# A change to a kernel

A Trainium2 kernel in Tile. Each change is traced through the code before it is run; then its result is given, and at the end why.

## The inputs

From the reference program:

~~~python
D_MODEL = 1024
BATCH = 1
SEQ = 256
DEPTH = 2
DEC_BATCH = 8
DEC_SEQ = 1
PAST_LEN = 256
PAGE_SIZE = 128
HEAD_DIM = 64
MIX_WIDTH = D_MODEL
A_HEADS = (MIX_WIDTH // 2) // HEAD_DIM
A_WIDTH = A_HEADS * HEAD_DIM
B_WIDTH = MIX_WIDTH - A_WIDTH
B_GROUPS = 4
B_GROUP_DIM = B_WIDTH // B_GROUPS
CHUNK = 128
MOBA_BLOCK = 256
MOBA_TOPK = 3
ROPE_THETA = 500000.0
ROPE_DIMS = HEAD_DIM // 4
C_HEADS = (MIX_WIDTH // 2) // HEAD_DIM
C_WIDTH = C_HEADS * HEAD_DIM
D_WIDTH = MIX_WIDTH - C_WIDTH
POOL_WINDOWS = (2, 4, 8, 16)
POOL_GROUPS = len(POOL_WINDOWS)
POOL_GROUP_DIM = D_WIDTH // POOL_GROUPS
POOL_STATE = max(POOL_WINDOWS) - 1
Q_BLOCK = 128
D_FF = ((8 * D_MODEL // 3 + 255) // 256) * 256
CONV_W = 3
EPS = 1e-6
kernel_name = "moba_gmlp_stickbreaking_pool_convffn_step"
~~~

The reference program's inputs, by name, type and shape:

~~~text
x_prompt: float32 [1, 256, 1024]
x_sample: float32 [8, 1, 1024]
cache_l0_kv: float32 [20, 128, 2, 8, 64]
cache_l1_kv: float32 [20, 128, 2, 8, 64]
page_table: int32 [8, 2]
state_l1_pool: float32 [8, 15, 512]
state_ffn_conv: float32 [2, 8, 2, 2816]
l0_norm: float32 [1024]
l0_w_in: float32 [1024, 2560]
l0_sgu_gain: float32 [512]
l0_sgu_w: float32 [4, 128, 128]
l0_sgu_b: float32 [4, 128]
l0_w_out: float32 [1024, 1024]
l1_norm: float32 [1024]
l1_w_in: float32 [1024, 2048]
l1_pool_w: float32 [4, 128, 128]
l1_pool_scale: float32 [512]
l1_w_out: float32 [1024, 1024]
ffn_norm: float32 [2, 1024]
ffn_w_gate: float32 [2, 1024, 2816]
ffn_w_up: float32 [2, 1024, 2816]
ffn_conv_w: float32 [2, 3, 2816]
ffn_conv_b: float32 [2, 2816]
ffn_w_down: float32 [2, 2816, 1024]
final_norm: float32 [1024]
~~~

## The kernel

This version passes the check below. Parts that the changes do not touch are left out, as marked.

~~~python
from contextlib import ExitStack
import numpy as np
import concourse.bass as bass
import concourse.tile as tile
from concourse import mybir
from concourse._compat import with_exitstack
F32 = mybir.dt.float32
F32R = mybir.dt.float32r
BF16 = mybir.dt.bfloat16
I32 = mybir.dt.int32
AF = mybir.ActivationFunctionType
ALU = mybir.AluOpType
AX = mybir.AxisListType
PSUM = bass.MemoryType.PSUM
P = 128
D = 1024
KD = D // P
SEQ = 256
NS = 8
T = SEQ + NS
TP = 272
WP = 144
X0 = 7
HD = 64
NH = 8
PAST = 256
PAGE = 128
NPG = PAST // PAGE
NPHYS = 20
DFF = 2816
NF = DFF // P
EPS = 1e-6
MMB = 4
KQ, MQ = 5, 6
WARM = 15
NEG = -1e30
SCALE = HD ** -0.5
POOLW = (2, 4, 8, 16)
NST = 15
def _split_order(ms, ks, group):
    half = len(ks) // 2
    out = []
    head, rest = ms[:group], ms[group:]
    for part in (ks[:half], ks[half:]):
        for m in head:
            out += [(m, k) for k in part]
    for m in rest:
        out += [(m, k) for k in ks]
    return out
# ... lines 50 to 66 left out
_PHASES = _phases()
_NB = sum(len(o) for _, o in _PHASES)
C8 = 6
_CHUNKS = [8] * C8 + [16] * ((_NB - 8 * C8) // 16)
assert sum(_CHUNKS) == _NB
_COLS = {"in0": {"q": 0, "k": 4, "v": 8, "bu": 12, "bv": 16}, "in1": {"q": 0, "k": 4, "v": 8, "u": 12}}
def _pack_weights(w_in0, w_out0, w_in1, w_out1, gate, up, down):
    def blocks(w):
        kt, mt = w.shape[0] // P, w.shape[1] // P
        return w.reshape(kt, P, mt, P).transpose(2, 0, 1, 3).reshape(mt * kt, P, P), kt
# ... lines 77 to 101 left out
_FIRST = [((0, 2), (0, 1)), ((2, 6), (1, 1)), ((6, 8), (1, 2)), ((8, 12), (2, 2)), ((12, 16), (2, 3)), ((16, 20), (3, 4)), ((20, 24), (4, 5)), ((0, 0), (5, 8))]
C1 = 3
NB1 = 8 * C1
def _first_cols(i):
    (b, e), (m, n) = _FIRST[i]
    return (KD if i == 0 else 0), (e - b) * P, (n - m) * T
def _pack_first(gain, x, chunks):
    w = np.concatenate([c.reshape(P, -1) for c in chunks[:C1]], 1)
    rows = []
    for i, ((b, e), (m, n)) in enumerate(_FIRST):
        rows.append(np.concatenate(([gain] if i == 0 else []) + [w[:, b * P:e * P], x[:, m:n].reshape(P, -1)], 1).reshape(-1))
    return np.concatenate(rows)
_VEC = {}
def _vec_layout():
    o = 0
    for n, w in (("n1", 8), ("f0", 8), ("f1", 8), ("fin", 8), ("sg", 4), ("ps", 4),
                 ("cw", 2 * 3 * NF), ("cb", 2 * NF), ("w00", 4), ("b00", 4)):
        _VEC[n] = (o, w)
        o += w
    return o
_NVEC = _vec_layout()
_CST = {}
def _consts():
    f = np.float32
    parts = []
    def add(name, a):
        full = np.zeros((P, a.shape[1]), f)
        full[: a.shape[0]] = a
        _CST[name] = (sum(x.shape[1] for x in parts), a.shape[1])
        parts.append(full)
# ... lines 132 to 136 left out
    C, S = np.ones((P, T), f), np.zeros((P, T), f)
# ... lines 138 to 142 left out
    _EDGE = np.zeros((P, 384), f)
    _EDGE[r[1:], r[1:]], _EDGE[r, 2 * P + r] = 1, 1
    _ROPE = np.ascontiguousarray(np.concatenate([C, S], 1))
    add("ident", np.eye(P, dtype=f))
    add("low", (r[None, :] >= r[:, None]).astype(f))
    g32, h32 = r // 32, r % 32
    used = (h32 < 2 * NS)[:, None]
# ... lines 150 to 152 left out
    add("icnt", np.concatenate([np.tile((f(1) / np.minimum(np.arange(16) + 1, w).astype(f))[None, :], (P, 1)) for w in POOLW], 1))
    return np.ascontiguousarray(np.concatenate(parts, 1))
_CST_ARR = _consts()
_INS = [
    ("w", ((_NB - NB1) * P * P,)), ("xw", (P * (KD + NB1 * P + KD * T),)), ("x", (P, KD * T)), ("vec", (P, _NVEC)), ("cst", _CST_ARR.shape), ("rope", (P, 2 * T)), ("edge", (P, 384)),
    ("kt0", (NPHYS, P, 512)), ("vp0", (NPHYS, P, 512)), ("kt1", (NPHYS, P, 512)), ("vp1", (NPHYS, P, 512)),
    ("cstate", (P, 2 * NF * 2 * NS)), ("pstate", (P, 4 * NS * 16)),
    ("sguw", (P, 512)), ("sgub", (P, 512)), ("poolw", (P, 512)),
]
_OUTS = [
    ("y", (P, 2 * D + KD * NS)), ("k0", (P, 4, T)), ("v0", (P, 4, T)), ("bvn", (P, 4, NS)),
    ("k1", (P, 4, T)), ("v1", (P, 4, T)), ("poolp", (P, 4, NST)), ("pools", (P, 4, NS, 16)),
    ("cv0", (P, NF, 10)), ("cv1", (P, NF, 10)), ("cs0", (P, NF, NS)), ("cs1", (P, NF, NS)),
]
@with_exitstack
def tile_decoder_step(ctx: ExitStack, tc: tile.TileContext, a):
    nc = tc.nc
    v, s, g = nc.vector, nc.scalar, nc.gpsimd
    fixed = [False]
    class TensorE:
        @staticmethod
        def keep(i):
            return tc.keep_in_program_order(i) if fixed[0] else i
        def matmul(self, *x, **k):
            return self.keep(nc.tensor.matmul(*x, **k))
        def transpose(self, *x, **k):
            return self.keep(nc.tensor.transpose(*x, **k))
    pe = TensorE()
    con = ctx.enter_context(tc.tile_pool(name="con", bufs=1))
    rawp = ctx.enter_context(tc.tile_pool(name="rawp", bufs=3))
    wsh = ctx.enter_context(tc.tile_pool(name="wsh", bufs=4))
    gap1 = ctx.enter_context(tc.tile_pool(name="gap1", bufs=1))
    wsl = ctx.enter_context(tc.tile_pool(name="wsl", bufs=4))
    gap2 = ctx.enter_context(tc.tile_pool(name="gap2", bufs=1))
    up = ctx.enter_context(tc.tile_pool(name="up", bufs=24))
    pp = ctx.enter_context(tc.tile_pool(name="pp", bufs=5))
    sm = ctx.enter_context(tc.tile_pool(name="sm", bufs=3))
    psm = ctx.enter_context(tc.tile_pool(name="psm", bufs=MMB, space=PSUM))
    psa = ctx.enter_context(tc.tile_pool(name="psa", bufs=8 - MMB, space=PSUM))
    def f4(name, shape=(P, 4, T), dt=F32):
        return up.tile(list(shape), dt, tag="u", name=name)
    def mv(name):
        return [f4(f"{name}_{x}", (P, 4, TP), F32R)[:, :, X0:X0 + T] for x in "hl"]
    def hl(tiles, k):
        return tiles[k // 4][0][:, k % 4, :], tiles[k // 4][1][:, k % 4, :]
    def at(name):
        return psa.tile([P, 512], F32, tag="at", name=name)
    X = con.tile([P, KD, T], F32, name="X")
    VEC = con.tile([P, _NVEC], F32, name="VEC")
    CST = con.tile([P, _CST_ARR.shape[1]], F32, name="CST")
    PT = con.tile([1, NS * NPG], I32, name="PT")
    CSTATE = con.tile([P, 2, 2, NF, NS], F32, name="CSTATE")
    C0 = con.tile([P, 2, NF, NS], F32, name="C0")
    PALL = con.tile([P, 4, NS, 16], F32, name="PALL")
    def mmb(name):
        return psm.tile([P, 512], F32, tag="mm", name=name)
    def vec(n):
        o, w = _VEC[n]
        return VEC[:, o:o + w]
    def cst(n):
        o, w = _CST[n]
        return CST[:, o:o + w]
    chunk_of, off = {}, 0
    coff = []
    for ci, c in enumerate(_CHUNKS):
        coff.append(off)
        for t in range(off // 8, (off + c) // 8):
            chunk_of[t] = ci
        off += c
    NT = _NB // 8
    raws, splits = {}, {}
    def late(dst, src):
        tc.keep_in_program_order(nc.sync.dma_start(dst, src))
    gap1.tile([P, 48], F32, name="gap1")
    gap2.tile([P, 8], F32, name="gap2")
    def wtiles(tt):
        return [p.tile([P, 8, WP], F32R, tag=f"w{x}", name=f"w{x}{tt}")[:, :, :P] for p, x in ((wsh, "h"), (wsl, "l"))]
    def by_block(w):
        return w.rearrange("p (b c) -> p b c", c=P)
    def raw(ci):
        if ci not in raws:
            n = _CHUNKS[ci] * P
            r = f4(f"raw{ci}", (P, n)) if ci < C8 else rawp.tile([P, n], F32, tag="raw", name=f"raw{ci}")
            o = (coff[ci] - NB1) * P * P
            raws[ci] = r
            late(r, a["w"][o:o + P * n].rearrange("(p f) -> p f", p=P))
        return raws[ci]
    LOOK = 3
    NEAR = (3, 5, 10, 12, 15)
    turned = {}
    pos = [0]
    R0 = []
    def split(t):
        if t == 2:
            raw(7)
        for tt in range(len(splits), min(t + (2 if t in NEAR else LOOK), NT - 1) + 1):
            ci = chunk_of[tt]
            for c in range(ci, min(ci + 3, len(_CHUNKS))):
                raw(c)
            o = (tt * 8 - coff[ci]) * P
            src = by_block(raws[ci][:, o:o + 8 * P])
            h, l = splits[tt] = wtiles(tt)
            i = s.activation(h, src, AF.Copy)
            if R0 and tt < 9:
                behind(i, last[0])
            if tt == 17:
                behind(i, turned["a", 3])
            if tt == 18:
                behind(i, turned["t", 3])
            i = v.tensor_tensor(l, src, h.bitcast(F32), ALU.subtract)
            if tt == 6:
                behind(i, summed)
            if tt == 13:
                behind(i, turned["k", 1])
            if tt == 18:
                behind(i, turned["bv"])
            if tt in (15, 16):
                behind(i, turned["p", 2 * tt - 29])
        return splits[t]
    spare = (4, 5, 48)
    def run(order, rhs, evac, hooks=None, ahead=None):
        hooks = sorted((hooks or {}).items())
        n = 0
        left, ps, some = {}, {}, []
        for m, k in order:
            left[m] = left.get(m, 0) + 1
        for m, k in order:
            i = pos[0]
            pos[0] += 1
            h, l = split(i // 8)
            c = i % 8
            if m not in ps:
                ps[m] = at(f"mm{i}") if i in spare else psm.tile([P, 512], F32, tag="mm", name=f"mm{i}")
                first = True
                if ahead and m[1] == KD - 2:
                    e = m[0], KD - 1
                    ps[e] = psm.tile([P, 512], F32, tag="mm", name=f"mm{i}_ahead")
                    ahead(ps[e][:, :T])
            else:
                first = False
            left[m] -= 1
            o = ps[m][:, :T]
            xh, xl = rhs(m, k)
            end = left[m] == 0
            held = bool(ahead) and m[1] == KD - 1
            three = [lambda f, o=o, w=w[:, c, :], x=x, e=e, s=held: pe.matmul(o, w, x, start=f, stop=e, skip_group_check=s)
                     for w, x, e in (((h, xh, False), (h, xl, False), (l, xh, end)) if i < 48 else ((l, xh, False), (h, xl, False), (h, xh, end)))]
            if i < MQ * KQ:
                some.append((three, first))
                if i + 1 in (2, 6, 8, 12, 16, 20, 24, 28, 30):
                    for j in range(3):
                        for f, b in some:
                            tc.keep_in_program_order(f[j](b and j == 0))
                    some.clear()
            else:
                for j, f in enumerate(three):
                    f(first and j == 0)
            if left[m] == 0:
                evac(m, o)
            n += 1
            while hooks and n >= round(8 * (hooks[0][0] + 1)):
                for f in hooks.pop(0)[1]:
                    f()
    orders = dict(_PHASES)
    regs = []
    def page_regs(n):
        for i in range(len(regs), len(regs) + n):
            regs.append(nc.sync.value_load(PT[0:1, i:i + 1], min_val=0, max_val=NPHYS - 1))
    CS = f4("ropecs", (P, 2, T))
    tc.keep_in_program_order(s.preload_act_table_set("natural_log_exp_and_others"))
    first, o = [], 0
    for i in range(len(_FIRST)):
        g_, w_, x_ = _first_cols(i)
        n = g_ + w_ + x_
        r = f4(f"xw{i}", (P, n))
        tc.keep_in_program_order(nc.sync.dma_start(r, a["xw"][o:o + P * n].rearrange("(p f) -> p f", p=P)))
        o += P * n
        first.append((r[:, :g_], r[:, g_:g_ + w_], r[:, g_ + w_:].rearrange("p (m t) -> p m t", t=T) if x_ else None))
    tc.keep_in_program_order(s.dma_start(PT, a["pt"]))
    for c in (3, 4):
        raw(c)
        page_regs(2)
    late(CS, a["rope"].rearrange("p (c t) -> p c t", c=2))
    raw(5)
    raw(6)
    page_regs(4)
    late(CST, a["cst"])
    page_regs(8)
    GAIN = first[0][0]
# ... lines 342 to 344 left out
    def busy():
        tc.keep_in_program_order(pe.matmul(pw[:1, :256], unit[0], unit[1], start=True, stop=True))
    for i in range(WARM):
        busy()
    ident = cst("ident")
    ones = con.tile([P, P], F32, name="ones")
    g.memset(ones, 1.0)
    onesr = con.tile([P, P], F32R, name="onesr")
    epst = con.tile([P, 1], F32, name="epst")
    g.memset(epst, EPS)
    def operand_tile(dst, m, src, gain, pin=False):
        h, l = dst[0][:, m % 4, :], dst[1][:, m % 4, :]
        i = s.activation(h, src, AF.Copy, scale=gain)
        j = v.scalar_tensor_tensor(l, src, gain, h.bitcast(F32), ALU.mult, ALU.subtract)
        if pin:
            tc.keep_in_program_order(i)
            tc.keep_in_program_order(j)
    class Norm:
        def __init__(self, name):
            self.name, self.acc = name, None
        def add(self, m):
            q = sm.tile([P, T], F32, tag="sq", name=f"sq_{self.name}{m}")
            s.activation(q, X[:, m, :], AF.Square)
            if self.acc is None:
                self.acc = q
            elif m == 1:
                n = sm.tile([P, T], F32, tag="acc", name=f"acc_{self.name}", bufs=2)
                g.tensor_tensor(n, self.acc, q, ALU.add)
                self.acc = n
            else:
                g.tensor_tensor(self.acc, self.acc, q, ALU.add)
        def split(self):
            self.hl = [sm.tile([P, T], F32R, tag=f"n{x}", name=f"n{x}_{self.name}", bufs=1) for x in "hl"]
            halves(*self.hl, self.acc)
        def finish(self):
            return rstd_of(self.hl, 1.0 / D, self.name, w=onesr)
    def rstd_of(parts, scale, name, pin=False, bank=None, w=None):
        p = (bank or at)(f"ns_{name}")
        for i, x in enumerate(parts):
            mm = pe.matmul(p[:, :T], ones if w is None else w, x, start=i == 0, stop=i == len(parts) - 1)
            if pin:
                tc.keep_in_program_order(mm)
        R = sm.tile([P, T], F32, tag="R", name=f"R_{name}", bufs=2)
        s.activation(R, p[:, :T], AF.Ln, bias=epst, scale=scale)
        last[0] = s.activation(R, R, AF.Exp, scale=-0.5)
        return R
    last = [None]
    def behind(i, j):
        tc.add_manual_dep(i.ins, j.ins.name, mybir.DependencyInfo(mybir.DependencyClass.NoSync, mybir.DependencyReason.DATA), reason="order")
    def halves(h, l, src):
        s.activation(h, src, AF.Copy)
        v.tensor_tensor(l, src, h.bitcast(F32), ALU.subtract)
    def page_list(cache, name):
        tiles, todo = [], []
        def load(i):
            if i % NPG == 0:
                tiles.append(f4(f"{name}_{i}", (P, NPG, 512)))
            late(tiles[i // NPG][:, i % NPG, :], cache[bass.ds(regs[i], 1), :, :].rearrange("o p f -> (o p) f"))
        return tiles, [lambda i=i: load(i) for i in range(NS * NPG)]
    def drip_of(todo, n):
        def f():
            for _ in range(min(n, len(todo))):
                todo.pop(0)()
        return f
    def sample_z(name):
        qz = f4(f"qz_{name}", (P, 4, NS, 32))
        g.memset(qz, 0.0)
        return qz
    def sample_q(qz, q4, copy):
        flat = qz.rearrange("p t s c -> p t (s c)")
        for c in range(2):
            b = 64 * c
            copy(flat[b:b + 64, :, c::34], q4[b:b + 64, :, SEQ:T])
        return qz
    def sample_score(ps, qz, kt, seqs):
        for sq in seqs:
            for t in range(4):
                pe.matmul(ps[32 * t:32 * t + 32, :PAST].rearrange("p (g k) -> p g k", g=NPG), qz[:, t, sq, :],
                          kt[sq][:, :, t * P:(t + 1) * P], start=sq == 0, stop=sq == NS - 1, skip_group_check=True)
    def to_pz(src, fn):
        for pg in range(NPG):
            w = src[:, pg * P:(pg + 1) * P].rearrange("p (t x) -> p t x", x=32)[:, :, :2 * NS].rearrange("p t (s c) -> p t s c", c=2)
            for gr in range(2):
                s.activation(PZ[:, pg, 4 * gr:4 * gr + 4, gr * NH:gr * NH + NH].rearrange("p s (t c) -> p t s c", c=2), w[:, :, 4 * gr:4 * gr + 4, :], fn)
    def sample_av(st, pz, vtiles, gr, name):
        if gr == 0:
            st["pv"] = at(f"pv_{name}")
        pv = st["pv"]
        for pg in range(NPG):
            for j in range(4):
                sq = 4 * gr + j
                pe.matmul(pv[32 * j:32 * j + 32, :], pz[:, pg, sq, :], vtiles[sq][:, pg, :],
                          start=gr == 0 and pg == 0, stop=gr == 1 and pg == NPG - 1, skip_group_check=True)
        if gr == 1:
            s.activation(st["msk"], pv, AF.Copy)
    def sample_av_of(st, pz, vtiles, gr, name):
        return lambda: sample_av(st, pz, vtiles, gr, name)
    def sample_out(msk, name):
        po = at(f"po_{name}")
        for t in range(4):
            pe.transpose(po[:, 126 * t:126 * t + P], msk[:, t * P:(t + 1) * P], ident)
        return [(64 * c, 4 * gr, po[64 * c:64 * c + 64, 8 * gr + c::32].rearrange("p (t s) -> p t s", s=4)) for gr in range(2) for c in range(2)]
    PZ = con.tile([P, NPG, NS, 32], F32, name="PZ")
    g.memset(PZ, 0.0)
    qz0 = sample_z("l0")
    def v_pair(vt, src, t, name, bank=None):
        p = (bank or at)(f"vtp_{name}{t}")
        for kb in range(2):
            pe.transpose(p[:, kb * P:(kb + 1) * P], src[:, kb * P:(kb + 1) * P], ident)
        s.activation(vt[:, :, t * P:(t + 1) * P], p[:, :2 * P].rearrange("p (b d) -> p b d", b=2), AF.Copy)
    def av(pav, vt, w0, w1, h):
        o = pav[64 * (h % 2):64 * (h % 2) + 64, :SEQ]
        o0 = o if len(w0.shape) == 2 else o.rearrange("p (c i b) -> p c i b", c=2, i=4)
        pe.matmul(o0, vt[:, 0, h * HD:(h + 1) * HD], w0, start=True, stop=False)
        pe.matmul(o[:, P:], vt[:, 1, h * HD:(h + 1) * HD], w1, start=False, stop=True)
    class Turn:
        def __init__(self, name):
            self.src, self.dst = [f4(f"{name}_{x}", (P, 4, 2, 4, 32)) for x in ("squares", "turned")]
        def squares(self, i, w):
            return v.transpose(self.src[:, :, :, i, :].rearrange("p j c b -> p c j b"), w[:, :SEQ].rearrange("p (c j b) -> p c j b", c=2, j=4))
        def move(self, ni=range(4)):
            for i in ni:
                for j in range(4):
                    late(self.dst[32 * j:32 * j + 32, i], self.src[32 * i:32 * i + 32, j])
        def of(self, i):
            return self.dst[:, :, :, i, :].rearrange("p i c b -> p c i b")
    def gelu_set():
        tc.keep_in_program_order(s.preload_act_table_set("gelu_apprx_tanh_and_others"))
    def sigmoid_set():
        tc.keep_in_program_order(s.preload_act_table_set("sigmoid_and_others"))
    def lnexp():
        tc.keep_in_program_order(s.preload_act_table_set("natural_log_exp_and_others"))
    def root_set():
        tc.keep_in_program_order(s.preload_act_table_set("sqrt_and_others"))
    class Hooks(dict):
        def at(self, n, f, *args):
            self.setdefault(n, []).append(lambda: f(*args))
    def conv_prep(l):
        cw = vec("cw")
        w = lambda i: cw[:, (l * 3 + i) * NF:(l * 3 + i + 1) * NF].unsqueeze(2).to_broadcast([P, NF, NS])
        t = sm.tile([P, NF, NS], F32, tag="cprep", name=f"cprep{l}", bufs=1)
        g.tensor_tensor(C0[:, l], CSTATE[:, l, 0], w(0), ALU.mult)
        g.tensor_tensor(t, CSTATE[:, l, 1], w(1), ALU.mult)
        g.tensor_tensor(C0[:, l], C0[:, l], t, ALU.add)
    def ffn(l, xg, nrm, down_evac, hooks=None, ahead=None):
        cw, cb = vec("cw"), vec("cb")
        wc = lambda i, j: cw[:, (l * 3 + i) * NF + j:(l * 3 + i) * NF + j + 1]
        cvo = sm.tile([P, NF, 10], F32, tag="cvo", name=f"cvo{l}", bufs=1)
        act = [mv(f"a{l}_{i}") for i in range((NF + 3) // 4)]
        half = {}
        R = None
        nrm.split()
        def norm():
            nonlocal R
            R = nrm.finish()
            gelu_set()
        def evac(m, o):
            n, j = m
            if n == "g":
                wk = f4(f"wk{l}_{j}", (P, 2, T))
                C = wk[:, 0, :]
                G = wk[:, 1, :]
# ... lines 507 to 514 left out
            else:
                wk = half.pop(j)
                C, A = wk[:, 0, :], wk[:, 1, :]
# ... lines 518 to 526 left out
    def residual(gain, name):
        xg = [mv(f"xg_{name}{i}") for i in range(2)]
        nrm = Norm(name)
        def evac(m, o):
            m = m[1]
            v.tensor_tensor(X[:, m, :], X[:, m, :], o, ALU.add)
            operand_tile(xg[m // 4], m, X[:, m, :], gain[:, m:m + 1])
            nrm.add(m)
        return xg, nrm, evac
    def final():
        nrm = Norm("fin")
        gain = vec("fin")
        keep = tc.keep_in_program_order
        parts = [slice(0, P), slice(P, T)]
        sq = sm.tile([P, T], F32, tag="R", name="sq_last", bufs=2)
        L = KD - 1
        def scaled(m):
            s.activation(X[:, m, :], X[:, m, :], AF.Copy, scale=gain[:, m:m + 1])
        def ahead(o):
            v.tensor_copy(o, X[:, L, :])
        def evac(m, o):
            m = m[1]
            if m < L:
                v.tensor_tensor(X[:, m, :], X[:, m, :], o, ALU.add)
                nrm.add(m)
                scaled(m)
                return
            for c in parts:
                keep(s.activation(sq[:, c], o[:, c], AF.Square))
            for c in parts:
                keep(v.tensor_scalar(X[:, L, c], o[:, c], gain[:, L:L + 1], None, ALU.mult))
        def rest():
            acc = nrm.acc
            p = [mmb(f"ns_fin{b}") for b in range(2)]
            Y = [f4(f"y{i}", (P, w)) for i, w in enumerate((D, D + KD * NS))]
            yt = {}
            def turn(b, *ms):
                z = (mmb if b and ms[0] in (0, 2) else at)(f"y{b}{ms[0]}")
                for i, m in enumerate(ms):
                    keep(pe.transpose(z[:, i * P:i * P + P], X[:, m, b * P:b * P + P], ident))
                    yt[b, m] = z
            def total(b, x, **k):
                keep(pe.matmul(p[b][:, 0:1], x[:, b * P:b * P + P], ones[:, 0:1], skip_group_check=True, **k))
            def spread(x, **k):
                keep(pe.matmul(p[1][:, 1:1 + NS], ones, x[:, SEQ:], skip_group_check=True, **k))
            R = [sm.tile([P, w], F32, tag=f"Rf{b}", name=f"R_fin{b}", bufs=1) for b, w in enumerate((1, 1, NS))]
            def root(b):
                keep(s.activation(R[b], (p[0][:, :1], p[1][:, :1], p[1][:, 1:1 + NS])[b], AF.Sqrt, bias=epst, scale=1.0 / D))
            def inv(b):
                keep(v.reciprocal(R[b], R[b]))
            def scale(b, m):
                y, w = Y[b][:, m * P:], 2 * P
                keep(v.tensor_scalar(y[:, :w], yt[b, m][:, :w], R[b], None, ALU.mult))
                keep(s.activation(y[:, w:2 * w], yt[b, m + 2][:, :w], AF.Copy, scale=R[b]))
            def store(b, x, y):
                keep(nc.sync.dma_start(a["y"][:, b * D + x:b * D + y], Y[b][:, x:y]))
# ... lines 583 to 607 left out
            inv(2)
            keep(g.tensor_tensor(Y[1][:, D:].rearrange("p (m s) -> p m s", s=NS), X[:, :, SEQ:T], R[2].unsqueeze(1).to_broadcast([P, KD, NS]), ALU.mult))
            scale(1, 4)
            store(1, D // 2, D + KD * NS)
        return evac, rest, ahead
    def pick(xg):
        return lambda m, k: hl(xg, k)
    def sub(ph, names):
        return [(m, k) for m, k in orders[ph] if m[0] in names]
    xg = [mv(f"xg_0{i}") for i in range(2)]
    for tt in range(C1):
        splits[tt] = wtiles(tt)
    def part(i, eng):
        (b, e), _ = _FIRST[i]
        h, l = [w[:, b % 8:b % 8 + e - b, :] for w in splits[b // 8]]
        src = by_block(first[i][1])
        tc.keep_in_program_order(s.activation(h, src, AF.Copy) if eng is s else v.tensor_copy(h, src))
        return lambda: tc.keep_in_program_order(v.tensor_tensor(l, src, h.bitcast(F32), ALU.subtract))
    keep = tc.keep_in_program_order
    def whole(tt, pieces=1):
        h, l = splits[tt] = wtiles(tt)
        ci = chunk_of[tt]
        o = (tt * 8 - coff[ci]) * P
        src = by_block(raws[ci][:, o:o + 8 * P])
        n = 8 // pieces
        for c in range(0, 8, n):
            keep(s.activation(h[:, c:c + n], src[:, c:c + n], AF.Copy))
            keep(v.tensor_tensor(l[:, c:c + n], src[:, c:c + n], h[:, c:c + n].bitcast(F32), ALU.subtract))
    def tile_by_v(m):
        xh, xl = [z[:, m, :] for z in xg[0]]
        keep(v.tensor_scalar(xh, xin[m], GAIN[:, m:m + 1], None, ALU.mult))
        keep(v.scalar_tensor_tensor(xl, xin[m], GAIN[:, m:m + 1], xh.bitcast(F32), ALU.mult, ALU.subtract))
    low = part(0, s)
    tile_by_v(0)
    low()
    part(1, s)()
    sq0 = [f4(f"sq0_{i}") for i in range(2)]
    def tile(m):
        operand_tile(xg[m // 4], m, xin[m], GAIN[:, m:m + 1], pin=True)
    def square(m):
        keep(s.activation(sq0[m // 4][:, m % 4, :], xin[m], AF.Square))
# ... lines 649 to 664 left out
    def sum0(q):
        keep(v.tensor_tensor(q[:, 0:2, :], q[:, 0:2, :], q[:, 2:4, :], ALU.add))
        keep(v.tensor_tensor(q[:, 0, :], q[:, 0, :], q[:, 1, :], ALU.add))
# ... lines 668 to 675 left out
    held = []
    def norm0():
        R = rstd_of([sq0[1][:, 0, :]], 1.0 / D, "n0", True)
        R0.append(R)
        for m, o in held:
            in0_evac(m, o)
        v.tensor_tensor(rope[:, 0, :], CS[:, 0, :], R, ALU.mult)
        v.scalar_tensor_tensor(rope[:, 2, :], CS[:, 1, :], SCALE, R, ALU.mult, ALU.mult)
        g.tensor_tensor(rope[:, 1, :], CS[:, 1, :], R, ALU.mult)
    mask0 = con.tile([P, 384], F32, name="mask0")
    g.memset(mask0, 0.0)
    def masks():
        tc.keep_in_program_order(s.activation(onesr, ones, AF.Copy))
        for b in (0, SEQ):
            tc.keep_in_program_order(s.activation(mask0[:, b + 1:b + P], cst("low")[:, :P - 1], AF.Copy, scale=NEG))
    q4, k4, v4 = f4("q4"), f4("k4"), f4("v4")
    bv4, bu4 = f4("bv4"), f4("bu4")
    shuf = [(i ^ 8) if i < 16 else i for i in range(32)]
    def in0_evac(m, o):
# ... lines 695 to 698 left out
        if n in "qk":
            d = (q4 if n == "q" else k4)[:, t, :]
            z = pp.tile([P, T], F32, tag="p", name=f"rz_{n}{t}")
# ... lines 702 to 706 left out
            v.tensor_tensor(z, z, rope[:, 2 if n == "q" else 1, :], ALU.mult)
            turned[m] = v.tensor_tensor(d, d, z, ALU.add)
        else:
            v.tensor_tensor({"v": v4, "bv": bv4, "bu": bu4}[n][:, t, :], o, R0[0], ALU.mult)
    ktiles, kload = page_list(a["kt0"], "K0")
    vtiles, vload = page_list(a["vp0"], "V0")
# ... lines 713 to 715 left out
    def heads(t):
        return [(q4[b:b + 64, t, :], k4[b:b + 64, t, :]) for b in (0, 64)]
    def s_qk(t):
        pss, hd = [at(f"S0_{2 * t + i}") for i in range(2)], heads(t)
        for ps, (qh, kh) in zip(pss, hd):
            tc.keep_in_program_order(pe.matmul(ps[:, 0:P], qh[:, 0:P], kh[:, 0:P], start=True, stop=False, skip_group_check=True))
        for ps, (qh, kh) in zip(pss, hd):
            tc.keep_in_program_order(pe.matmul(ps[:, P:384], qh[:, P:SEQ], kh[:, 0:SEQ], start=False, stop=True, skip_group_check=True))
        for i, ps in enumerate(pss):
            s_soft(2 * t + i, ps)
    def s_soft(h, ps):
        st = sm.tile([P, 4], F32, tag="st", name=f"st0_{h}")
        pr = pp.tile([P, 384], F32, tag="p", name=f"p0_{h}")
        for i, (c0, c1) in enumerate(((0, P), (P, 384))):
            v.tensor_tensor_reduce(pr[:, c0:c1], ps[:, c0:c1], mask0[:, c0:c1], -1.0, 3e38, ALU.add, ALU.min, st[:, i:i + 1])
        for i, (c0, c1) in enumerate(((0, P), (P, 384))):
            s.activation(pr[:, c0:c1], pr[:, c0:c1], AF.Exp, bias=st[:, i:i + 1], scale=-1.0, accum_out=st[:, 2 + i:3 + i])
        v.reciprocal(st[:, 2:4], st[:, 2:4])
        turned["p", h] = v.tensor_scalar(pr[:, 0:P], pr[:, 0:P], st[:, 2:3], None, ALU.mult)
        turned["a", h] = s.activation(pr[:, P:384], pr[:, P:384], AF.Copy, scale=st[:, 3:4])
        st0["p", h] = pr
    def s_squares(h):
        if h == 0:
            turn0.append(Turn("turn0"))
        turned["p", h] = turn0[0].squares(h, st0["p", h])
    def s_own():
        pt = mmb("pt0_own")
        for i in range(4):
            pe.transpose(pt[:, i * P:(i + 1) * P], st0.pop(("p", i))[:, SEQ:384], ident)
        pT = f4("pT0_own", (P, 4, P))
        turned["t", 3] = s.activation(pT, pt.rearrange("p (i q) -> p i q", q=P), AF.Copy)
        for i in range(4):
            st0["pT", i] = turn0[0].of(i), pT[:, i, :]
    turn0 = []
    def s_tr(h):
        pr = st0.pop(("p", h))
        if h % 2 == 0:
            st0["two"] = f4(f"pT0_{h // 2}", (P, 2, 384))
        pT = st0["two"][:, h % 2, :]
        st0["pT", h] = pT[:, :SEQ], pT[:, SEQ:]
        pt = at(f"pt0_{h}")
        for i in range(3):
            pe.transpose(pt[:, i * P:(i + 1) * P], pr[:, i * P:(i + 1) * P], ident)
        s.activation(pT, pt[:, :384], AF.Copy)
    def s_av(t):
        if t == 0:
            catA.extend(mv("catA0"))
        pav = at(f"pav0_{t}")
        for h in (2 * t, 2 * t + 1):
            av(pav, vt, *st0.pop(("pT", h)), h)
        halves(catA[0][:, t, :SEQ], catA[1][:, t, :SEQ], pav[:, :SEQ])
    L1 = PAST + 1
    def sm_soft():
        own = sm.tile([P, 4, 32], F32, tag="own", name="own", bufs=1)
        g.memset(own, 0.0)
        for c in range(2):
            b = 64 * c
            v.tensor_tensor(own[b:b + 64, :, c:2 * NS:2], q4[b:b + 64, :, SEQ:T], k4[b:b + 64, :, SEQ:T], ALU.mult)
        pS = st0["sc"]
        for t in range(4):
            pe.matmul(pS[32 * t:32 * t + 32, PAST:L1], own[:, t, :], ones[:, 0:1], start=True, stop=True, skip_group_check=True)
        st = sm.tile([P, 2], F32, tag="sts", name="sts", bufs=1)
        v.tensor_reduce(st[:, 0:1], pS[:, :L1], AX.X, ALU.max, negate=True)
        pr = pp.tile([P, L1], F32, tag="p", name="psamp")
        s.activation(pr, pS[:, :L1], AF.Exp, bias=st[:, 0:1], accum_out=st[:, 1:2])
        v.reciprocal(st[:, 1:2], st[:, 1:2])
        v.tensor_scalar(pr, pr, st[:, 1:2], None, ALU.mult)
        ow = sm.tile([P, 4 * NS], F32, tag="ow", name="ow", bufs=1)
        v.tensor_scalar(ow, cst("sm"), pr[:, PAST:L1], None, ALU.mult)
        st0["ps"], st0["ow"] = pr, ow
    def sm_tr():
        pr = st0["ps"]
        pP = mmb("pP")
        for pg in range(NPG):
            pe.transpose(pP[:, pg * P:(pg + 1) * P], pr[:, pg * P:(pg + 1) * P], ident)
        to_pz(pP, AF.Copy)
        pO = mmb("pO")
        pe.matmul(pO[:, :4 * NS], cst("hs"), st0["ow"], start=True, stop=True)
        ob = sm.tile([P, 4, NS], F32, tag="ob", name="ob", bufs=1)
        s.activation(ob, pO[:, :4 * NS].rearrange("p (t s) -> p t s", s=NS), AF.Copy)
        st0["ob"] = ob
        st0["msk"] = f4("msk0", (P, 512))
    def sm_out():
        osam = sm.tile([P, 4, NS], F32, tag="osam", name="osam", bufs=1)
        v.tensor_tensor(osam, st0["ob"], v4[:, :, SEQ:T], ALU.mult)
        for b, q, po in sample_out(st0["msk"], "l0"):
            o = osam[b:b + 64, :, q:q + 4]
            v.tensor_tensor(o, o, po, ALU.add)
        halves(catA[0][:, :, SEQ:T], catA[1][:, :, SEQ:T], osam)
    sguc = f4("sguc", (P, 2, 4, P))
    def sgu_load():
        late(sguc[:, 0], a["sguw"].rearrange("p (g t) -> p g t", t=P))
        late(sguc[:, 1], a["sgub"].rearrange("p (g t) -> p g t", t=P))
        g.tensor_tensor(sguc[:, 0], sguc[:, 0], cst("low").unsqueeze(1).to_broadcast([P, 4, P]), ALU.mult)
    def sum4(e, t4, name):
        acc = sm.tile([P, T], F32, tag="acc", name=name, bufs=2)
        tc.keep_in_program_order(e.tensor_tensor(acc, t4[:, 0, :], t4[:, 1, :], ALU.add))
        e.tensor_tensor(acc, acc, t4[:, 2, :], ALU.add)
        e.tensor_tensor(acc, acc, t4[:, 3, :], ALU.add)
        return acc
    SUM1, SUM2 = g, v
    def parts(x, name):
        h, l = [sm.tile([P, T], F32R, tag=f"n{e}", name=f"n{e}_{name}", bufs=1) for e in "hl"]
        s.activation(h, x, AF.Copy)
        g.tensor_tensor(l, x, h.bitcast(F32), ALU.subtract)
        return [h, l]
    def gm_first():
        i = s.preload_act_table_set("gelu_apprx_tanh_and_others")
        tc.keep_in_program_order(i)
        behind(i, last[0])
        tc.keep_in_program_order(s.activation(bv4, bv4, AF.Gelu_apprx_tanh))
        lnexp()
    def gm_mean():
        st0["acc"] = parts(sum4(SUM1, bv4, "bsum"), "bsum")
    def gm_var():
        pmu = mmb("pmu")
        for i, x in enumerate(st0["acc"]):
            pe.matmul(pmu[:, :T], onesr, x, start=i == 0, stop=i == 1)
        mu = sm.tile([P, T], F32, tag="sq", name="mu")
        s.activation(mu, pmu[:, :T], AF.Copy, scale=1.0 / 512)
        turned["bv"] = v.tensor_tensor(bv4, bv4, mu.unsqueeze(1).to_broadcast([P, 4, T]), ALU.subtract)
    def gm_square():
        sq4 = f4("sq4")
        behind(s.activation(sq4, bv4, AF.Square), turned["t", 3])
        st0["acc"] = parts(sum4(SUM2, sq4, "bsq"), "bsq")
    def gm_norm():
        Rb = rstd_of(st0["acc"], 1.0 / 512, "sgu", bank=mmb, w=onesr)
        for t in range(4):
            v.scalar_tensor_tensor(bv4[:, t, :], bv4[:, t, :], vec("sg")[:, t:t + 1], Rb, ALU.mult, ALU.mult)
        bvn = sm.tile([P, 4, NS], F32, tag="bvn", name="bvn", bufs=1)
        g.tensor_copy(bvn, bv4[:, :, SEQ:T])
        st0["bvn"] = bvn
    def gm_tr(t):
        if t == 0:
            st0["vgt"] = f4("vgt", (P, 2, 512))
            catB.extend(mv("catB0"))
        v_pair(st0["vgt"], bv4[:, t, :], t, "sgu", mmb)
    def gm_own():
        wide = lambda n: vec(n).unsqueeze(2).to_broadcast([P, 4, NS])
        bs = bv4[:, :, SEQ:T]
        g.tensor_tensor(bs, bs, wide("w00"), ALU.mult)
        g.tensor_tensor(bs, bs, wide("b00"), ALU.add)
    def gm_gate(t):
        pf = mmb(f"pf{t}")
        for c in range(2):
            pe.matmul(pf[:, c * P:(c + 1) * P], st0["vgt"][:, c, t * P:(t + 1) * P], sguc[:, 0, t, :], start=True, stop=True)
        v.tensor_tensor(bv4[:, t, :SEQ].rearrange("p (c t) -> p c t", c=2), pf[:, :SEQ].rearrange("p (c t) -> p c t", c=2),
                        sguc[:, 1, t, :].unsqueeze(1).to_broadcast([P, 2, P]), ALU.add)
        v.tensor_tensor(bu4[:, t, :], bu4[:, t, :], bv4[:, t, :], ALU.mult)
        halves(catB[0][:, t, :], catB[1][:, t, :], bu4[:, t, :])
    def gm_gelu():
        i = s.preload_act_table_set("gelu_apprx_tanh_and_others")
        tc.keep_in_program_order(i)
        behind(i, last[0])
        tc.keep_in_program_order(s.activation(bu4, bu4, AF.Gelu_apprx_tanh))
    hk = Hooks()
    fixed[0] = True
    blk = lambda b, f, *x: hk.at(b / 8 - 1, f, *x)
    def sm_q():
        st0["qz"] = sample_q(qz0, q4, lambda o, i: s.activation(o, i, AF.Copy))
    def sm_score():
        st0["sc"] = mmb("sc0")
        sample_score(st0["sc"], st0["qz"], ktiles, range(NS))
    def late_x(m):
        late(X[:, m:m + 2, :], a["x"].rearrange("p (m t) -> p m t", t=T)[:, m:m + 2, :])
    for n in range(8):
        blk(24 + 8 * n, drip_of(kload, 2))
        blk((96, 99, 112, 118, 124, 130, 136, 142)[n], drip_of(vload, 2))
    blk(143, lambda: turn0[0].move((0, 1)))
    blk(150, lambda: turn0[0].move((2, 3)))
    blk(43, norm0)
    blk(44, masks)
    blk(49, gm_first)
    blk(64, late, VEC, a["vec"])
    blk(72, sm_q)
    for t in range(4):
        blk((97, 123)[t // 2], s_qk, t)
    for h, b in enumerate((114, 114, 121, 121)):
        blk(b, s_squares, h)
    blk(122, s_own)
    blk(122, gm_square)
    for h, b in ((4, 133), (5, 133), (6, 140), (7, 140)):
        blk(b, s_tr, h)
    blk(96, sgu_load)
    blk(62, gm_mean)
    blk(120, gm_var)
    blk(123, sm_score)
    blk(123, sm_soft)
    blk(134, gm_norm)
    blk(135, gm_gelu)
    blk(144, sm_tr)
    blk(156, lambda: late(a["bvn"], st0["bvn"]))
    for t in range(4):
        blk((150, 150, 151, 152)[t], gm_tr, t)
    blk(152, gm_own)
    for t in range(4):
        blk((154, 154, 157, 157)[t], gm_gate, t)
    for t, b in enumerate((146, 154, 162)):
        if b <= 160:
            blk(b, lambda t=t: v_pair(vt, v4[:, t, :], t, "v0"))
    run(orders["in0"], pick(xg), in0_evac, hk)
    hk = Hooks()
    for m in range(0, KD, 2):
        blk(2, late_x, m)
    blk(5, late, a["k0"], k4)
    for t, b in enumerate((146, 154, 162) + (165,)):
        if b > 160:
            blk(b - 160, lambda t=t: v_pair(vt, v4[:, t, :], t, "v0"))
    blk(5, late, a["v0"], v4)
    for l in range(2):
        blk(24, late, a[f"cs{l}"], CSTATE[:, l, 1])
    for i in range(2):
        blk(8, sample_av_of(st0, PZ, vtiles, i, "l0"))
    for t in range(4):
        blk(8, s_av, t)
    blk(12, sm_out)
    blk(44, lnexp)
    late(CSTATE, a["cstate"].rearrange("p (l i j s) -> p l i j s", l=2, i=2, j=NF))
    for l in range(2):
        conv_prep(l)
    xg, nrm, evac = residual(vec("f0"), "f0")
    run(orders["out0"], pick([catA, catB]), evac, hk)
    norm_f = nrm
    xg1, nrm1, evac = residual(vec("n1"), "n1")
    ktiles, kload = page_list(a["kt1"], "K1")
    vtiles, vload = page_list(a["vp1"], "V1")
    hk = Hooks()
    for n in range(8):
        hk.at(n, drip_of(kload, 2))
    ffn(0, xg, norm_f, evac, hk)
    late(PALL, a["pstate"].rearrange("p (g s i) -> p g s i", g=4, s=NS))
    xg = xg1
    nrm1.split()
    q4, k4, v4 = f4("q4b"), f4("k4b"), f4("v4b")
    vt = f4("vt1", (P, 2, 512))
    catA, catB = [], []
    pw, pws = f4("pw", (P, 4, P)), f4("pws", (P, 2, 4, P), F32R)
    late(pw, a["poolw"].rearrange("p (g d) -> p g d", d=P))
    pwh, pwl = pws[:, 0], pws[:, 1]
    plp = sm.tile([P, 4, NST], F32, tag="plp", name="plp", bufs=1)
    icnt = cst("icnt").rearrange("p (g i) -> p g i", g=4)
    st1 = {}
    qz1 = sample_z("l1")
    R = None
    def norm1():
        nonlocal R
        R = nrm1.finish()
        sigmoid_set()
    edge = f4("edge", (P, 384))
    late(edge, a["edge"])
    keeps = [con.tile([P, 385], F32, name=f"keep{i}") for i in range(2)]
    for z in keeps:
        g.memset(z[:, P:P + 1], 0.0)
        g.memset(z[:, 384:385], 0.0)
    def stick(w, z, t):
        n, keep = 384, keeps[t % 2]
        for a0, a1 in ((1, P), (P + 1, n)):
            s.activation(keep[:, a0:a1], z[:, a0:a1], AF.Sigmoid, scale=-1.0)
        s.activation(w, z, AF.Sigmoid)
        v.tensor_tensor_scan(keep[:, 1:n][:, ::-1], keep[:, 1:n][:, ::-1], edge[:, 1:][:, ::-1], 0.0, ALU.mult, ALU.max)
        v.tensor_tensor(w, w, keep[:, 1:], ALU.mult)
    def stick_all(w, z):
        n = PAST
        keep = sm.tile([P, T], F32, tag="sq", name="keep_s")[:, :n]
        s.activation(keep, z, AF.Sigmoid, scale=-1.0)
        s.activation(w, z, AF.Sigmoid)
        v.tensor_tensor_scan(keep[:, ::-1], keep[:, ::-1], edge[:, P:P + 1].to_broadcast([P, n]), 1.0, ALU.mult, ALU.max)
        v.tensor_tensor(w[:, :n - 1], w[:, :n - 1], keep[:, 1:], ALU.mult)
    turn1 = Turn("turn1")
    def z_qk(t):
        pss = [at(f"Z1_{2 * t + i}") for i in range(2)]
        hd = [(q4[b:b + 64, t, :], k4[b:b + 64, t, :]) for b in (0, 64)]
        for ps, (qh, kh) in zip(pss, hd):
            pe.matmul(ps[:, 0:P], qh[:, 0:P], kh[:, 0:P], start=True, stop=False, skip_group_check=True)
        for ps, (qh, kh) in zip(pss, hd):
            pe.matmul(ps[:, P:384], qh[:, P:SEQ], kh[:, 0:SEQ], start=False, stop=True, skip_group_check=True)
        for i, ps in enumerate(pss):
            w = st1["w", 2 * t + i] = pp.tile([P, 384], F32, tag="p", name=f"w1_{2 * t + i}")
            stick(w, ps[:, :384], 2 * t + i)
        if t == 1:
            for i in range(4):
                turn1.squares(i, st1["w", i])
        if t == 3:
            lnexp()
    def z_own():
        pt = at("pt1_own")
        for i in range(4):
            pe.transpose(pt[:, i * P:(i + 1) * P], st1.pop(("w", i))[:, SEQ:384], ident)
        pT = f4("pT1_own", (P, 4, P))
        s.activation(pT, pt.rearrange("p (i q) -> p i q", q=P), AF.Copy)
        for i in range(4):
            st1["pT", i] = turn1.of(i), pT[:, i, :]
    def z_tr(t):
        pT = f4(f"pT1_{t}", (P, 2, 384))
        for hh in range(2):
            st1["pT", 2 * t + hh] = pT[:, hh, :SEQ], pT[:, hh, SEQ:]
            w, pt = st1.pop(("w", 2 * t + hh)), at(f"pt1_{2 * t + hh}")
            for i in range(3):
                pe.transpose(pt[:, i * P:(i + 1) * P], w[:, i * P:(i + 1) * P], ident)
            s.activation(pT[:, hh, :], pt[:, :384], AF.Copy)
    def z_av(t):
        if t == 0:
            catA.extend(mv("catA1"))
        pav = at(f"pav1_{t}")
        for h in (2 * t, 2 * t + 1):
            av(pav, vt, *st1.pop(("pT", h)), h)
        halves(catA[0][:, t, :SEQ], catA[1][:, t, :SEQ], pav[:, :SEQ])
    def zs_score():
        ps = mmb("sc1")
        sample_score(ps, sample_q(qz1, q4, lambda o, i: s.activation(o, i, AF.Copy)), ktiles, range(NS))
        w = st1["zs"] = pp.tile([P, PAST], F32, tag="p", name="zs")
        stick_all(w, ps[:, :PAST])
    def zs_tr():
        pP = mmb("pP1")
        for pg in range(NPG):
            pe.transpose(pP[:, pg * P:(pg + 1) * P], st1["zs"][:, pg * P:(pg + 1) * P], ident)
        to_pz(pP, AF.Copy)
        st1["msk"] = f4("msk1", (P, 512))
    def zs_out():
        osam = sm.tile([P, 4, NS], F32, tag="osam", name="osam1", bufs=1)
        for b, q, po in sample_out(st1["msk"], "l1"):
            s.activation(osam[b:b + 64, :, q:q + 4], po, AF.Copy)
        halves(catA[0][:, :, SEQ:T], catA[1][:, :, SEQ:T], osam)
    PW = 16
    U, A, B = [f4(f"pool{x}", (P, 4, PW + SEQ)) for x in "uab"]
    for z in (U, A, B):
        g.memset(z[:, :, 0:PW], 0.0)
    pl = f4("pl")
    def pool_in(t, o):
        v.tensor_tensor(U[:, t, PW:], o[:, :SEQ], R[:, :SEQ], ALU.mult)
        v.tensor_tensor(PALL[:, t, :, NST], o[:, SEQ:T], R[:, SEQ:T], ALU.mult)
    def pool_sum():
        g.tensor_copy(plp, U[:, :, PW + SEQ - NST:])
        src = U
        for t, W in enumerate(POOLW):
            d = A if t % 2 == 0 else B
            v.tensor_tensor(d[:, t:, PW:], src[:, t:, PW:], src[:, t:, PW - W // 2:PW + SEQ - W // 2], ALU.add)
            src = d
            v.scalar_tensor_tensor(pl[:, t, :SEQ], src[:, t, PW:], 1.0 / W, U[:, t, PW:], ALU.mult, ALU.subtract)
            ss = sm.tile([P, NS], F32, tag="ss", name=f"ss{t}", bufs=2)
            v.tensor_reduce(ss, PALL[:, t, :, 16 - W:16], AX.X, ALU.add)
            v.scalar_tensor_tensor(pl[:, t, SEQ:T], ss, 1.0 / W, PALL[:, t, :, NST], ALU.mult, ALU.subtract)
        for e, src in enumerate((A, B)):
            hd = sm.tile([P, 2, 16], F32, tag="hd", name=f"hd{e}", bufs=2)
            v.tensor_tensor(hd, src[:, e::2, PW:PW + 16], icnt[:, e::2, :], ALU.mult)
            v.tensor_tensor(pl[:, e::2, :16], hd, U[:, e::2, PW:PW + 16], ALU.subtract)
    plx = []
    def pool_split():
        catB.extend(mv("catB1"))
        plx.extend(mv("plx"))
        halves(*plx, pl)
    def pool_mix(t):
        pm = mmb(f"pm{t}")
        h, l = [z[:, t, :] for z in plx]
        for i, (w, x) in enumerate(((pwl, h), (pwh, l), (pwh, h))):
            pe.matmul(pm[:, :T], w[:, t, :], x, start=i == 0, stop=i == 2)
        hh, ll = catB[0][:, t, :], catB[1][:, t, :]
        gs = vec("ps")[:, t:t + 1]
        s.activation(hh, pm[:, :T], AF.Copy, scale=gs)
        v.scalar_tensor_tensor(ll, pm[:, :T], gs, hh.bitcast(F32), ALU.mult, ALU.subtract)
    def in1_evac(m, o):
        n, t = m
        if n == "q":
            v.scalar_tensor_tensor(q4[:, t, :], o, SCALE, R, ALU.mult, ALU.mult)
        elif n == "u":
            pool_in(t, o)
        else:
            v.tensor_tensor((k4 if n == "k" else v4)[:, t, :], o, R, ALU.mult)
    hk = Hooks()
    fixed[0] = True
    blk = lambda b, f, *x: hk.at(b / 8 - 1, f, *x)
    blk(14, norm1)
    blk(33, pool_sum)
    for n in range(8):
        blk(40 + 8 * n, drip_of(vload, 2))
    blk(72, zs_score)
    for t in range(4):
        blk((83, 103)[t // 2], z_qk, t)
    blk(82, zs_tr)
    blk(103, turn1.move)
    blk(104, z_own)
    blk(122, z_tr, 2)
    blk(84, late, a["poolp"], plp)
    blk(84, late, a["pools"], PALL)
    blk(112, late, a["k1"], k4)
    blk(50, halves, pwh, pwl, pw)
    blk(73, pool_split)
    for i, b in enumerate((79, 81, 95, 98)):
        blk(b, pool_mix, i)
    for t, b in enumerate((113, 123, 127)):
        blk(b, lambda t=t: v_pair(vt, v4[:, t, :], t, "v1", mmb))
    run(orders["in1"], pick(xg), in1_evac, hk)
    hk = Hooks()
    blk(2, z_tr, 3)
    blk(3, lambda: v_pair(vt, v4[:, 3, :], 3, "v1"))
    for i in range(2):
        blk(8, sample_av_of(st1, PZ, vtiles, i, "l1"))
    for t in range(4):
        blk(8, z_av, t)
    blk(12, zs_out)
    blk(12, late, a["v1"], v4)
    xg, nrm, evac = residual(vec("f1"), "f1")
    run(orders["out1"], pick([catA, catB]), evac, hk)
    norm_f = nrm
    evac, rest, ahead = final()
    ffn(1, xg, norm_f, evac, None, ahead)
    rest()
def _lay(inp):
    f = {n: np.asarray(x) for n, x in inp.items()}
    x = np.concatenate([f["x_prompt"].reshape(SEQ, D), f["x_sample"].reshape(NS, D)])
    col = lambda w: w.reshape(-1, P).T
    kt = lambda c: c[:, :, 0].reshape(NPHYS, P, 4, P).transpose(0, 3, 2, 1).reshape(NPHYS, P, 512)
    vecs = {"n1": col(f["l1_norm"]), "f0": col(f["ffn_norm"][0]), "f1": col(f["ffn_norm"][1]),
            "fin": col(f["final_norm"]), "sg": col(f["l0_sgu_gain"]), "ps": col(f["l1_pool_scale"]),
            "cw": col(f["ffn_conv_w"].reshape(-1)), "cb": col(f["ffn_conv_b"].reshape(-1)),
            "w00": np.tile(f["l0_sgu_w"][:, 0, 0][None, :], (P, 1)), "b00": np.tile(f["l0_sgu_b"][:, 0][None, :], (P, 1))}
    ws = _pack_weights(f["l0_w_in"], f["l0_w_out"], f["l1_w_in"], f["l1_w_out"], f["ffn_w_gate"], f["ffn_w_up"], f["ffn_w_down"])
    xt = x.T.reshape(KD, P, T).transpose(1, 0, 2)
    return {
        "w": np.concatenate(ws[C1:]),
        "xw": _pack_first(col(f["l0_norm"]), xt, ws),
        "x": xt.reshape(P, KD * T),
        "vec": np.concatenate([vecs[n] for n in _VEC], 1),
        "cst": _CST_ARR,
        "rope": _ROPE,
        "edge": _EDGE,
        "kt0": kt(f["cache_l0_kv"]), "vp0": f["cache_l0_kv"][:, :, 1].reshape(NPHYS, P, 512),
        "kt1": kt(f["cache_l1_kv"]), "vp1": f["cache_l1_kv"][:, :, 1].reshape(NPHYS, P, 512),
        "pt": f["page_table"].reshape(1, NS * NPG),
        "cstate": f["state_ffn_conv"].reshape(2, NS, 2, NF, P).transpose(4, 0, 2, 3, 1).reshape(P, -1),
        "pstate": np.pad(f["state_l1_pool"].reshape(NS, NST, 4, P).transpose(3, 2, 0, 1), ((0, 0), (0, 0), (0, 0), (0, 1))).reshape(P, -1),
        "sguw": f["l0_sgu_w"].transpose(2, 0, 1).reshape(P, 512),
        "sgub": np.tile(f["l0_sgu_b"].reshape(1, 512), (P, 1)),
        "poolw": f["l1_pool_w"].transpose(1, 0, 2).reshape(P, 512),
    }
def kernel(**inputs):
    import concourse.bacc as _bacc
    from concourse.bass_utils import run_bass_kernel_spmd as _run
    nc = _bacc.Bacc("TRN2", target_bir_lowering=False, num_devices=1)
    lay = _lay(inputs)
    arrays, aps = {}, {}
    for n, arr in lay.items():
        arr = np.ascontiguousarray(arr)
        arrays["in_" + n] = arr
        aps[n] = nc.dram_tensor("in_" + n, arr.shape, mybir.dt.from_np(arr.dtype), kind="ExternalInput").ap()
    for n, shape in _OUTS:
        aps[n] = nc.dram_tensor("out_" + n, shape, F32, kind="ExternalOutput").ap()
    with tile.TileContext(nc, schedule_with_timeline_sim=True) as tc:
        tile_decoder_step(tc, aps)
    r = _run(nc, [arrays], core_ids=[0])
    o = {n: np.asarray(r.results[0]["out_" + n]) for n, _ in _OUTS}
    y = o["y"]
    y = np.concatenate([y[:, :D], y[:, D:2 * D], y[:, 2 * D:].reshape(P, KD, NS).transpose(2, 1, 0).reshape(NS, D)])
    def kv(k, w):
        st = np.stack([o[k].transpose(2, 1, 0).reshape(T, NH, HD), o[w].transpose(2, 1, 0).reshape(T, NH, HD)], 1)
        return st[None, :SEQ], st[SEQ:, None]
    kv0p, kv0s = kv("k0", "v0")
    kv1p, kv1s = kv("k1", "v1")
    bvn = o["bvn"].transpose(2, 1, 0).reshape(NS, 1, 512)
    poolp = o["poolp"].transpose(2, 1, 0).reshape(1, NST, 512)
    pools = o["pools"][..., 1:].transpose(2, 3, 1, 0).reshape(NS, NST, 512)
    cvp, cvs = [], []
    for l in range(2):
# ... lines 1179 to 1181 left out
        cvs.append(np.stack([cs, cv[2:10]], 1))
    out = (y[None, :SEQ], y[SEQ:, None], kv0p, kv0s, bvn, kv1p, kv1s, poolp, pools, np.stack(cvp), np.stack(cvs))
    return tuple(np.ascontiguousarray(z) for z in out)
~~~

## The check

Each version is built for the chip and then run in the instruction-level simulator with its race detector on. The run must end, and the outputs must be finite and agree with the reference within bounds. A version can fail by a data race, a semaphore race, a deadlock, NaN or inf, wrong values, a read of memory that it has not written, or a refusal by the build. The simulator fills memory that was never written with NaN and refuses most reads of bytes that still belong to an earlier tile. Tile gives a tile its slot at its first write; tiles of one tag take their slots in the order in which the code first writes them, while other ready work may be reordered; a deadlock over slots is found when the kernel is built.

## Change 1, to the kernel above

~~~diff
--- before.py
+++ after.py
@@ -1088,12 +1088,12 @@
     blk(33, pool_sum)
     for n in range(8):
         blk(40 + 8 * n, drip_of(vload, 2))
-    blk(72, zs_score)
     for t in range(4):
-        blk((83, 103)[t // 2], z_qk, t)
-    blk(82, zs_tr)
+        blk((83, 104)[t // 2], z_qk, t)
+    blk(83, zs_score)
+    blk(112, zs_tr)
     blk(103, turn1.move)
-    blk(104, z_own)
+    blk(103, z_own)
     blk(122, z_tr, 2)
     blk(84, late, a["poolp"], plp)
     blk(84, late, a["pools"], PALL)
~~~

### Trace

1. The diff, in order.
- `blk(72, zs_score)` is removed and `blk(83, zs_score)` is added after the `z_qk` loop. It touches K1 pages, `qz1`, bank `sc1` (tag "mm") and `zs` (tag "p").
- `z_qk` 2 and 3 move from 103 to 104. They touch tag "at" and tag "p".
- `zs_tr` moves from 82 to 112. It touches `PZ`, `pP1` and `msk1`.
- `z_own` moves from 104 to 103, after `turn1.move`. It touches `pt1_own` and `pT1_own`.

2. Hook order. `run` fires a hook once `n >= round(8 * (hooks[0][0] + 1))`, which is block b, and after the evacuation of that block. Hooks sharing one key run in insertion order. The new order is 79 and 81 `pool_mix` 0 and 1, then 83 `z_qk` 0, `z_qk` 1, `zs_score`, then 103 `move` and `z_own`, 104 `z_qk` 2 and 3, 112 `zs_tr`.

3. Does `z_own` at 103 have its inputs? It pops `("w", 0..3)`, stored by `z_qk` 0 and 1 at 83. `turn1.squares` ran inside `z_qk(1)`. The names exist, so this closes.

4. Does tag "p", with `bufs=5`, hold? First writes are w1_0..3, then `zs`, which makes five. `z_own`'s transposes at 103 free w1_0..3 ahead of w1_4..7 at 104, while `zs` lives until 112. Five are live at most, so "p" is sound.

5. Does `zs_tr` at 112 still precede its consumers? `sample_av_of(st1, PZ, ...)` runs in the out1 phase at block 8, and `st1["msk"]` is set before that. This closes.

6. The late `zs_score` also delays the release of the K1 pages. They are eight tiles of tag "u" (`up`, `bufs=24`), loaded by hooks in ffn 0, and their only readers are the `sample_score` matmuls. `qz1` is held just as long. How many "u" tiles are live before block 83?
- The order of in1 comes from `_phases`, which is left out. The printed hooks bound it: `pool_sum` at 33 needs all u, the passing `zs_score` at 72 needs all q, and `z_qk` 0 and 1 at 83 need k0 and k1. At eight blocks per column tile that gives u by 32, q by 72 and two k by 80.
- After `pool_sum`, `U`, `A` and `B` have no more readers. Live are `xg1` 4, K1 8, `qz1`, `edge`, `pl`: 15. `pw` is also live until 50.
- `q4b` makes 16. `halves(pwh, pwl, pw)` at 50 brings `pws` and ends `pw`: 17.
- `drip_of(vload, 2)` writes one V1 tile each at 40, 48, 56, 64 and 72. V1 tiles are read only in out1, so this gives 22.
- `k4b` makes 23.

7. Block 73, `pool_split`: `halves(*plx, pl)` first writes two more tiles. `plx` h is number 24 and `plx` l number 25. `pl` cannot free a slot, because the instruction writing l reads it.

8. Could another tile be released instead? `xg1` is the moving operand to the end of in1. `edge` is read by later sticks, `pws` by `pool_mix` up to 98, `q4b` and `k4b` from 83 on, and V1 in out1. Only K1 and `qz1` remain, and both wait for `zs_score`.

9. Can `zs_score` run first? With `fixed[0] = True`, `TensorE.keep` pins every matmul and transpose in program order. `pool_mix(0)` at 79 comes before `zs_score` at 83, and its second product reads `l` of `plx`. So `pool_mix(0)` waits for `plx` l, which waits for a K1 or `qz1` slot, which waits for score matmuls behind `pool_mix(0)` on TensorE. That is a cycle.

10. Does an error of one or two in the count matter? `pool_mix(0)` also first writes the two `catB1` tiles at 79, V1_5 arrives at 80, and `turn1` squares is written inside `z_qk(1)` before `zs_score`. With `pl` gone, the demand ahead of the scores is 4+8+1+1+1+2+6+2+2+1 = 28 against 24. A blocked V1_5 DMA would also stall the pinned sync stream carrying weights. The excess does not depend on the exact position of `k4b`.

11. Contrast with the old place: at 72 about 23 tiles were live, and the scores then freed nine before `plx`. This agrees with the passing version.

12. Weighing: the "p", `PZ` and name checks closed. The "u" slots run out at `plx` l, and their release sits behind `pool_mix` in the pinned TensorE order, on every schedule. The forecast is a deadlock over slots, found when the kernel is built.

Verdict before the run: it deadlocks (chance of passing: 4 in 100).

### Result

The version deadlocked.

~~~text
DeadlockException: Deadlock detected!
Tile wh107_4507 (needed by I-4509, InstActivation from kernel.py::255) is waiting for a slot of tag 'wh' of pool 'wsh' (bufs=4); all of that tag's slots are held by wh103_4357, wh104_4394, wh105_4427, wh106_4462.
Tile plx_l_4473 (needed by I-4475, InstTensorTensor from kernel.py::396) is waiting for a slot of tag 'u' of pool 'up' (bufs=24); all of that tag's slots are held by K1_0_3406, K1_10_3581, K1_12_3612, K1_14_3645, K1_2_3439, K1_4_3471, K1_6_3504, K1_8_3535, V1_0_4319, V1_2_4354, V1_4_4389, V1_6_4424, V1_8_4457, edge_4110, k4b_4101, pl_4126, plx_h_4472, pws_4105, q4b_4100, qz_l1_4108, xg_n10_h_1763, xg_n10_l_1764, xg_n11_h_1765, xg_n11_l_1766.
If the tiles on a line above must be live at the same time, raise bufs= for their tag or give some of them another tag.
  line 1163, in kernel: with tile.TileContext(nc, schedule_with_timeline_sim=True) as tc:
~~~

## Trying a fix

Steps 6 to 9 found this: `plx_l_4473` is the 25th "u" tile, and the 24 holders listed include the eight K1 tiles and `qz_l1_4108`, which only `zs_score` releases. The `wh107_4507` line is likely fallout. `blk(83, zs_score)` is the faulty line; it must precede `pool_split` at 73.

~~~diff
--- before.py
+++ after.py
@@ -1091,5 +1091,5 @@
     for t in range(4):
         blk((83, 104)[t // 2], z_qk, t)
-    blk(83, zs_score)
+    blk(72, zs_score)
     blk(112, zs_tr)
     blk(103, turn1.move)
~~~

Scores at 72 free nine "u" slots before `plx`, as in the passing version. The new risk is `zs`, now live from 72 to 112: with w1_0 to w1_3 it fills the five "p" slots, but `z_own` at 103 releases those four before w1_4 to w1_7 at 104. The "u" demand only falls before 112; `vt1` and `pT1_2` then bring about 23 of 24. The table sets keep their order. Chance of passing: 93 in 100.

The patched version passed the check.

The run confirms the cure, though not on a chip: `plx` gets its slots. It gives up one line of the change, the scores behind `z_qk` 0 and 1; the other moves stay. The words "it must precede `pool_split` at 73" ask for more than the cycle needs: the score matmuls have to come before `pool_mix(0)` at 79 in the pinned TensorE order, and 72 is only the place that was run. Two statements in the forecast are wrong. "demand only falls before 112": at 103 `pT1_own` comes a block earlier. "about 23 of 24": `edge` and `q4b` end at 104, and `msk1` is first written only in out1, so a recount gives about 20.

## Why change 1 failed

The trace and the try had the cycle right. The deciding rule comes from the tile slots and from `fixed[0] = True`: a tile waits for a slot at its first write, and the readers that would release one must not be pinned behind an instruction that needs that tile. Before the change, `blk(72, zs_score)` placed those readers ahead of `pool_split` at 73, and so ahead of `pool_mix(0)` at 79, the first pinned instruction that needs `plx` l. The other line of the message, on tag `wh`, is likely a consequence of the stalled matmuls.

On a chip. The build stops while the instructions are being ordered, so no program exists and nothing reaches a chip.

The trace in hindsight. Steps 6 to 9 decided it. Step 6 leaned on the left-out `_phases` for when `q4b` and `k4b` are first written; the message settles that both were held.

Step 10 is false in one name: "V1_5 arrives at 80". `page_list` names tiles by `i`, so the sixth tile, dripped at 80, is V1_10; its total of 28 stands on recount. That later demand does not appear in the message, nor does the stalled V1 load, and the cycle closes without either. The `wh` line was not foreseen. The patched version passed with `z_own` at 103 and `zs_tr` at 112, which bears out steps 3 to 5 for the hooks that stayed moved.

To carry over. When a hook holding the last readers of many tiles moves later, count the live tiles of that tag at each first write it now falls behind. If the count exceeds `bufs`, check whether those readers are pinned behind an instruction that needs the waiting tile.
